# A change to a kernel

A Trainium2 kernel in Tile for eight cores. Each change is traced through the code before it is run; then its result is given, and at the end why.

## The inputs

From the reference program:

~~~python
D_MODEL = 1024
BATCH = 1
SEQ = 512
DEPTH = 2
N_MIXERS = 4
RMS_EPS = 1e-6
LN_EPS = 1e-5
SSD_EXPAND = 2
SSD_D_INNER = SSD_EXPAND * D_MODEL
SSD_HEAD_DIM = 64
SSD_N_HEADS = SSD_D_INNER // SSD_HEAD_DIM
SSD_N_GROUPS = 8
SSD_HEADS_PER_GROUP = SSD_N_HEADS // SSD_N_GROUPS
SSD_D_STATE = 128
SSD_CONV = 4
SSD_CHUNK = 128
SSD_BC_DIM = SSD_N_GROUPS * SSD_D_STATE
SSD_CONV_DIM = SSD_D_INNER + 2 * SSD_BC_DIM
SSD_IN_DIM = SSD_D_INNER + SSD_CONV_DIM + SSD_N_HEADS
CONF_WIDTH = D_MODEL
CONF_KERNEL = 31
LRU_WIDTH = 1280
LRU_BLOCK = 256
LRU_N_BLOCKS = LRU_WIDTH // LRU_BLOCK
LRU_CONV = 4
LRU_C = 8.0
SGU_CHUNK = 128
SGU_FFN = 4 * D_MODEL
SGU_HALF = SGU_FFN // 2
SGU_GROUPS = 8
SGU_GROUP_DIM = SGU_HALF // SGU_GROUPS
FFN_HIDDEN = 2816
FFN_CONV = 3
kernel_name = 'hybrid_interleaved_ssd_conformer_rglru_gmlp'
_first_inputs = setup_float32
_narrow_inputs = setup_float32
~~~

The reference program's inputs, by name, type and shape, before any split over the cores:

~~~text
x: bfloat16 [1, 512, 1024]
norm_mix: bfloat16 [2, 1024]
norm_ffn: bfloat16 [2, 1024]
norm_final: bfloat16 [1024]
a_in_proj: bfloat16 [1, 1024, 6176]
a_conv_w: bfloat16 [1, 4, 4096]
a_conv_b: bfloat16 [1, 4096]
a_dt_bias: bfloat16 [1, 32]
a_log: bfloat16 [1, 32]
a_d_skip: bfloat16 [1, 32]
a_norm: bfloat16 [1, 2048]
a_out_proj: bfloat16 [1, 2048, 1024]
b_pw1_w: bfloat16 [1, 1024, 2048]
b_pw1_b: bfloat16 [1, 2048]
b_dw_w: bfloat16 [1, 31, 1024]
b_dw_b: bfloat16 [1, 1024]
b_ln_g: bfloat16 [1, 1024]
b_ln_b: bfloat16 [1, 1024]
b_pw2_w: bfloat16 [1, 1024, 1024]
b_pw2_b: bfloat16 [1, 1024]
c_in_w: bfloat16 [0, 1024, 2560]
c_in_b: bfloat16 [0, 2560]
c_conv_w: bfloat16 [0, 4, 1280]
c_conv_b: bfloat16 [0, 1280]
c_ga_w: bfloat16 [0, 5, 256, 256]
c_ga_b: bfloat16 [0, 5, 256]
c_gx_w: bfloat16 [0, 5, 256, 256]
c_gx_b: bfloat16 [0, 5, 256]
c_lambda: bfloat16 [0, 1280]
c_out_w: bfloat16 [0, 1280, 1024]
c_out_b: bfloat16 [0, 1024]
d_in_w: bfloat16 [0, 1024, 4096]
d_in_b: bfloat16 [0, 4096]
d_ln_g: bfloat16 [0, 2048]
d_ln_b: bfloat16 [0, 2048]
d_sp_w: bfloat16 [0, 8, 128, 128]
d_sp_b: bfloat16 [0, 8, 128]
d_out_w: bfloat16 [0, 2048, 1024]
d_out_b: bfloat16 [0, 1024]
f_up_w: bfloat16 [2, 1024, 5632]
f_conv_w: bfloat16 [2, 3, 5632]
f_conv_b: bfloat16 [2, 5632]
f_down_w: bfloat16 [2, 2816, 1024]
~~~

## The kernel

This version passes the check below.

~~~python
from concourse import mybir
import concourse.bass as bass
A = mybir.AluOpType
F = mybir.ActivationFunctionType
MESH = ("core_a", "core_b", "hbm")
def input_shard_spec():
    return {
        "a_out_proj": (None, MESH, None),
        "f_down_w": (None, MESH, None),
        "a_dt_bias": (None, MESH),
        "a_log": (None, MESH),
        "a_d_skip": (None, MESH),
        "a_norm": (None, MESH),
        "b_dw_w": (None, None, MESH),
        "b_dw_b": (None, MESH),
    }
def kernel(tc, ins, outs):
    nc = tc.nc
    bf, f32 = mybir.dt.bfloat16, mybir.dt.float32
    V, S, G, T = nc.vector, nc.scalar, nc.gpsimd, nc.tensor
    ds = bass.ds
    out = outs[0]
    GRP = [list(range(8))]
    W = 256
    x = ins["x"][0]
    pid = nc.partition_id()
    with tc.sbuf_pool(name="wp", bufs=1) as wp, tc.sbuf_pool(name="tp", bufs=2) as tp, \
            tc.psum_pool(name="pm", bufs=7) as pm, tc.psum_pool(name="pk", bufs=1) as pk, tc.manual_schedule():
        def wt(name, shape, dt=bf, tag=None):
            return wp.tile(shape, dt, name=name, tag=tag or name)
        def mm_ps():
            return pm.tile([128, 512], f32, name="mm")
        def sm_ps():
            return pm.tile([128, 512], f32, name="mm")
        def tr_ps():
            return pm.tile([128, 1024], bf, name="mm")
        def bc(ap, shape):
            return ap.to_broadcast(shape)
        xall = wt("xall", [128, 4, 1024], tag="shA")
        xt = [xall[:, i, :] for i in range(4)]
        xo = wt("xo", [64, 1024])
        nm_nat = wt("nm_nat", [10, 128])
        gbc = wt("gbc", [128, 1024])
        cv_nat = wt("cv_nat", [5, 512])
        p_nat = wt("p_nat", [83, 128])
        f_nat = wt("f_nat", [16, 352])
        al = wt("al", [128, 4])
        dtb = wt("dtb", [128, 4])
        dk = wt("dk", [128, 4])
        w_x = wt("w_x", [128, 8, 256], tag="shB0")
        w_b = wt("w_b", [128, 8, 128])
        w_c = wt("w_c", [128, 8, 128])
        w_z = wt("w_z", [128, 8, 256], tag="shB1")
        w_dt = wt("w_dt", [128, 8, 4])
        w_o = wt("w_o", [128, 2, 1024])
        w_up = [[wt(f"w_up0{v}", [128, 8, 352]) for v in range(2)], None]
        w_dn = [wt("w_dn0", [128, 3, 1024]), None]
        w_p2 = wt("w_p2", [128, 8, 1024])
        ident = wt("ident", [128, 128])
        identf = wt("identf", [32, 32], f32)
        ones = wt("ones", [128, 512])
        onesf = wt("onesf", [32, 128], f32)
        oinv = wt("oinv", [128, 128])
        U = wt("U", [128, 128])
        mneg = wt("mneg", [128, 128])
        mhalf = wt("mhalf", [128, 4], f32)
        V.memset(ones[:], 1.0)
        G.affine_select(out=ident[:], in_=ones[:, 0:128], pattern=[[-1, 128]], compare_op=A.is_equal,
                        fill=0.0, base=0, channel_multiplier=1)
        V.memset(p_nat[:], 0.0)
        V.memset(onesf[:], 1.0)
        V.memset(mhalf[:], -0.5)
        G.affine_select(out=U[:], in_=ones[:, 0:128], pattern=[[1, 128]], compare_op=A.is_ge,
                        fill=0.0, base=0, channel_multiplier=-1)
        V.memset(oinv[:], 1.0 / 1024.0)
        Q = nc.sync
        ip = ins["a_in_proj"][0]
        cw, cb_ = ins["a_conv_w"][0], ins["a_conv_b"]
        def wload(q, dst, src, c0, n):
            return q.dma_start(out=dst, in_=src[:, ds(c0, n)].rearrange("(t p) c -> p t c", p=128))
        for i in range(4):
            Q.dma_start(out=xt[i], in_=x[128 * i:128 * i + 128, :])
        S.dma_start(out=gbc[:], in_=ins["norm_mix"][0].partition_broadcast(128))
        G.dma_start(out=dtb[:], in_=ins["a_dt_bias"][0].partition_broadcast(128))
        G.dma_start(out=al[:], in_=ins["a_log"][0].partition_broadcast(128))
        G.dma_start(out=cv_nat[0:4, 256:384], in_=cw[:, ds(pid * 128 + 2048, 128)])
        G.dma_start(out=cv_nat[0:4, 384:512], in_=cw[:, ds(pid * 128 + 3072, 128)])
        G.dma_start(out=cv_nat[0:4, 0:256], in_=cw[:, ds(pid * 256, 256)])
        wload(Q, w_dt[:], ip, pid * 4 + 6144, 4)
        wload(Q, w_b[:], ip, pid * 128 + 4096, 128)
        wload(Q, w_c[:], ip, pid * 128 + 5120, 128)
        Q.dma_start(out=cv_nat[4:5, 0:256], in_=cb_[:, ds(pid * 256, 256)])
        Q.dma_start(out=cv_nat[4:5, 256:384], in_=cb_[:, ds(pid * 128 + 2048, 128)])
        Q.dma_start(out=cv_nat[4:5, 384:512], in_=cb_[:, ds(pid * 128 + 3072, 128)])
        wload(Q, w_x[:], ip, pid * 256 + 2048, 256)
        wload(Q, w_z[:], ip, pid * 256, 256)
        Q.dma_start(out=dk[:], in_=ins["a_d_skip"][0].partition_broadcast(128))
        Q.dma_start(out=nm_nat[0:8, :], in_=ins["norm_mix"][1].rearrange("(t p) -> t p", p=128))
        Q.dma_start(out=nm_nat[8:10, :], in_=ins["a_norm"][0].rearrange("(r p) -> r p", p=128))
        Q.dma_start(out=w_o[:], in_=ins["a_out_proj"][0].rearrange("(t p) c -> p t c", p=128))
        for b in range(2):
            Q.dma_start(out=xo[32 * b:32 * b + 32, :], in_=x[ds(pid * 32 + 256 * b, 32), :])
        def fcol(l, v, k):
            return 6 * v + 3 * l + k if k < 3 else 12 + 2 * v + l
        def ffn_loads(l):
            fu, fd = ins["f_up_w"][l], ins["f_down_w"][l]
            for v in range(2):
                wload(Q, w_up[l][v][:], fu, pid * 352 + 2816 * v, 352)
            Q.dma_start(out=w_dn[l][:, 0:2, :], in_=fd[0:256, :].rearrange("(t p) c -> p t c", p=128))
            Q.dma_start(out=w_dn[l][0:96, 2, :], in_=fd[256:352, :])
        ffn_loads(0)
        for v in range(2):
            for l in range(2):
                Q.dma_start(out=f_nat[6 * v + 3 * l:6 * v + 3 * l + 3, :], in_=ins["f_conv_w"][l][:, ds(pid * 352 + 2816 * v, 352)])
            Q.dma_start(out=f_nat[12 + 2 * v:14 + 2 * v, :], in_=ins["f_conv_b"][:, ds(pid * 352 + 2816 * v, 352)])
        Q.dma_start(out=p_nat[0:16, :], in_=ins["norm_ffn"].rearrange("l (t p) -> (l t) p", p=128))
        Q.dma_start(out=p_nat[16:24, :], in_=ins["norm_final"].rearrange("(t p) -> t p", p=128))
        Q.dma_start(out=p_nat[24:32, :], in_=ins["b_pw2_b"][0].rearrange("(t p) -> t p", p=128))
        Q.dma_start(out=p_nat[32:40, :], in_=ins["b_ln_g"][0].rearrange("(t p) -> t p", p=128))
        Q.dma_start(out=p_nat[40:48, :], in_=ins["b_ln_b"][0].rearrange("(t p) -> t p", p=128))
        Q.dma_start(out=p_nat[48:50, :], in_=ins["b_pw1_b"][0].rearrange("(v c) -> v c", v=2)[:, ds(pid * 128, 128)])
        Q.dma_start(out=p_nat[50:81, :], in_=ins["b_dw_w"][0])
        Q.dma_start(out=p_nat[82:83, :], in_=ins["b_dw_b"][:, :])
        Q.dma_start(out=w_p2[:], in_=ins["b_pw2_w"][0].rearrange("(t p) c -> p t c", p=128))
        NE = 9
        ex = {}
        for b in range(2):
            ex["ys", b] = wt(f"r_ys{b}", [128, 8, 256])
            ex["sq", b] = wt(f"r_sq{b}", [128, 8, 32])
            ex["r1", b] = wt(f"r_r1{b}", [128, 8, 32], f32)
            ex["u1", b] = wt(f"r_u1{b}", [128, 8, 256])
            ex["f1", b] = wt(f"r_f1{b}", [128, 8, 256])
            ex["u2", b] = wt(f"r_u2{b}", [128, 8, 256])
            ex["cf", b] = wt(f"r_cf{b}", [128, 8, 32])
        bufs = list(ex.values())
        for b in range(2):
            ex["u3", b] = ex["u1", b]
            ex["f2", b] = ex["f1", b]
            ex["o", b] = ex["u2", b]
            ex["r3", b] = ex["r1", b]
        keys = list(ex)
        with tc.collective(replica_groups=GRP, shared_outs=[t_[:] for t_ in bufs], sems=len(keys)) as cc:
            sem = {k: cc.sems[i] for i, k in enumerate(keys)}
            def ag(key, src):
                n = cc.remote_dma_broadcast_einops(ex[key][:], src, remote_sem=sem[key], repeat="R p f -> S p R f")
                cc.wait_inc(sem[key], n, acquire=[ex[key][:]])
            def a2a(key, src):
                o = ex[key][:]
                n = cc.remote_dma_broadcast_einops(o, src, remote_sem=sem[key], rearrange="R p S f -> S p R f")
                cc.wait_inc(sem[key], n, acquire=[ex[key][:]])
            keep = pk.tile([128, 512], f32, name="keep")
            def warm(n):
                for _ in range(n):
                    T.matmul(keep[:], lhsT=ident[:], rhs=ones[:], start=True, stop=True)
            def run(main, *sides, every=1):
                sides = list(sides)
                for i, _ in enumerate(main):
                    if i % every == every - 1:
                        for sd_ in sides:
                            next(sd_, None)
                for sd_ in sides:
                    for _ in sd_:
                        pass
            def chain(*gens):
                for g_ in gens:
                    yield from g_
            def sums(p, lhs):
                for i, l_ in enumerate(lhs):
                    T.matmul(p[0:32, 0:1], lhsT=l_, rhs=ones[:, 0:1], start=(i == 0), stop=(i == len(lhs) - 1))
            def rstd_diag(p, scale, eps):
                v = tp.tile([32, 1], f32, name="rv")
                V.tensor_scalar(v[:], p[0:32, 0:1], scale, eps, A.mult, A.add)
                r = tp.tile([32, 1], f32, name="rr")
                G.tensor_tensor(r[:], v[:], mhalf[0:32, 0:1], A.pow)
                d_ = tp.tile([32, 32], f32, name="rd")
                V.tensor_scalar(d_[:], identf[:], r[:], None, A.mult)
                return d_
            def spread(p, d_):
                T.matmul(p[:, 32:64], lhsT=onesf[:], rhs=d_[:], start=True, stop=True)
                return p[:, 32:64]
            def k8(t_):
                return t_.rearrange("p (k e) -> p k e", k=8)
            def norm_steps(b, gcol, finish):
                sq = tp.tile([128, 8, 32], bf, name="nsq")
                S.activation(sq[:], h[b][:], F.Square)
                hg = tp.tile([128, 8, 32], f32, name="hg")
                G.tensor_tensor(hg[:], h[b][:], bc(gcol.unsqueeze(2), [128, 8, 32]), A.mult)
                yield
                p = sm_ps()
                sums(p, [sq[:, k, :] for k in range(8)])
                d_ = rstd_diag(p, 1.0 / 1024.0, 1e-6)
                yield
                r = spread(p, d_)
                u = tp.tile([128, 8, 32], bf, name="nu")
                V.tensor_tensor(u[:], hg[:], bc(r.unsqueeze(1), [128, 8, 32]), A.mult)
                finish(u)
                yield
            def send_u(key):
                def f(u):
                    ag(key, u[:].rearrange("p k e -> p (k e)"))
                return f
            def norm_late_steps(b, gcol, ukey, rkey):
                u = tp.tile([128, 8, 32], bf, name="nu")
                V.tensor_tensor(u[:], h[b][:], bc(gcol.unsqueeze(2), [128, 8, 32]), A.mult)
                ag((ukey, b), u[:].rearrange("p k e -> p (k e)"))
                sq = tp.tile([128, 8, 32], bf, name="nsq")
                S.activation(sq[:], h[b][:], F.Square)
                yield
                p = sm_ps()
                sums(p, [sq[:, k, :] for k in range(8)])
                d_ = rstd_diag(p, 1.0 / 1024.0, 1e-6)
                yield
                r = spread(p, d_)
                rs = tp.tile([128, 32], f32, name="nrs")
                V.tensor_copy(rs[:], r)
                ag((rkey, b), rs[:])
                yield
            def reduce8(key, n):
                p = sm_ps()
                rc = ex[key]
                for r in range(8):
                    T.matmul(p[:, 0:n], lhsT=ident[:], rhs=rc[:, r, :], start=(r == 0), stop=(r == 7))
                return p
            def uview(key):
                return ex[key][:].rearrange("p r (k e) -> p r k e", k=8)
            def resid_steps(key, b, gcol, finish):
                p = reduce8((key, b), 256)
                V.tensor_tensor(h[b][:], k8(p[:, 0:256]), h[b][:], A.add)
                yield from norm_steps(b, gcol, finish)
            rsy = {}
            def ssd_rstd_steps(b):
                q = sm_ps()
                sums(q, [ex["sq", b][:, i, :] for i in range(8)])
                d_ = rstd_diag(q, 1.0 / 2048.0, 1e-6)
                yield
                r = spread(q, d_)
                rsy[b] = tp.tile([128, 32], f32, name="rsy")
                V.tensor_copy(rsy[b][:], r)
                yield
            def ssd_resid_steps(b):
                p = reduce8(("ys", b), 256)
                yt2 = tp.tile([128, 8, 32], f32, name="yt2")
                V.tensor_tensor(yt2[:], k8(p[:, 0:256]), bc(rsy[b][:].unsqueeze(1), [128, 8, 32]), A.mult)
                V.tensor_tensor(h[b][:], h[b][:], yt2[:], A.add)
                yield from norm_late_steps(b, g_ffn[0], "u1", "r1")
            S.preload_act_table_set("natural_log_exp_and_others")
            u0all = wt("u0all", [128, 2, 8, 256], tag="shC")
            u0 = [u0all[:, b] for b in range(2)]
            ss0 = [wt(f"ss0{b}", [128, 2], f32) for b in range(2)]
            r0 = [wt(f"r0{b}", [128, 2], f32) for b in range(2)]
            junk = wt("junk", [128, 1024], tag="snd0")
            junkv = wt("junkv", [128, 1024], tag="snd1")
            S.activation(junk[:], xt[0], F.Square, accum_out=ss0[0][:, 0:1])
            V.scalar_tensor_tensor(junkv[:], xt[1], 1.0, xt[1], A.mult, A.mult, accum_out=ss0[0][:, 1:2])
            S.activation(junk[:], xt[2], F.Square, accum_out=ss0[1][:, 0:1])
            S.activation(junk[:], xt[3], F.Square, accum_out=ss0[1][:, 1:2])
            def rstd0(b):
                v0 = tp.tile([128, 2], f32, name="v0")
                V.tensor_scalar(v0[:], ss0[b][:], 1.0 / 1024.0, 1e-6, A.mult, A.add)
                G.tensor_tensor(r0[b][:], v0[:], mhalf[:, 0:2], A.pow)
            def scale_g(i):
                V.tensor_tensor(xt[i], xt[i], gbc[:], A.mult)
            def xpose(i):
                b = i // 2
                xg = wt(f"xg{i}", [128, 1024], tag=f"fdg{i % 2}")
                V.tensor_scalar(xg[:], xt[i], r0[b][:, i % 2:i % 2 + 1], None, A.mult)
                t2_ = [tr_ps(), tr_ps()]
                for k in range(8):
                    T.transpose(t2_[k // 4][:, 128 * (k % 4):128 * (k % 4) + 128], xg[:, 128 * k:128 * k + 128], ident[:])
                o = u0[b][:, :, 128 * (i % 2):128 * (i % 2) + 128]
                S.activation(o[:, 0:4, :], t2_[0][:, 0:512].rearrange("p (k s) -> p k s", k=4), F.Copy)
                V.tensor_copy(o[:, 4:8, :], t2_[1][:, 0:512].rearrange("p (k s) -> p k s", k=4))
            pdt = sm_ps()
            def dt_mm(c):
                b = c // 2
                for k in range(8):
                    T.matmul(pdt[:, 4 * c:4 * c + 4], lhsT=u0[b][:, k, 128 * (c % 2):128 * (c % 2) + 128],
                             rhs=w_dt[:, k, :], start=(k == 0), stop=(k == 7))
            rstd0(0)
            scale_g(0)
            scale_g(1)
            V.tensor_copy(identf[:], ident[0:32, 0:32])
            V.tensor_scalar(mneg[:], U[:], 30000.0, -30000.0, A.mult, A.add)
            warm(13)
            xpose(0)
            warm(2)
            xpose(1)
            rstd0(1)
            scale_g(2)
            scale_g(3)
            rawt = wt("rawt", [128, 4, 3 + 512])
            G.memset(rawt[:, :, 0:3], 0.0)
            wsel = [lambda k: w_x[:, k, 0:128], lambda k: w_x[:, k, 128:256], lambda k: w_b[:, k, :], lambda k: w_c[:, k, :]]
            def in_pair(b, i0):
                p = mm_ps()
                for e in range(2):
                    for k in range(8):
                        T.matmul(p[:, W * e:W * e + W], lhsT=wsel[i0 + e](k), rhs=u0[b][:, k, :], start=(k == 0), stop=(k == 7))
                V.tensor_copy(rawt[:, i0:i0 + 2, 3 + W * b:3 + W * b + W], p[:].rearrange("p (e t) -> p e t", e=2))
            cvp = wt("cvp", [128, 4, 5], f32)
            dg = wt("dg", [128, 16, 128])
            Dc = wt("Dc", [128, 2], f32)
            gn = wt("gn", [128, 10], f32)
            def conv_params():
                t1 = tr_ps()
                for i in range(4):
                    T.transpose(t1[:, 8 * i:8 * i + 5], cv_nat[:, 128 * i:128 * i + 128], ident[0:5, 0:5])
                V.tensor_copy(cvp[:], t1[:, 0:32].rearrange("p (i k) -> p i k", i=4)[:, :, 0:5])
                for i in (2, 3, 0, 1):
                    G.tensor_tensor(dg[:, 4 * i:4 * i + 4, :], bc(ident[:].unsqueeze(1), [128, 4, 128]),
                                    bc(cvp[:, i, 0:4].unsqueeze(2), [128, 4, 128]), A.mult)
            dt_mm(0)
            dt_mm(1)
            warm(3)
            xpose(2)
            warm(2)
            xpose(3)
            dt_mm(2)
            dt_mm(3)
            conv_params()
            ea = wt("ea", [128, 4], f32)
            S.activation(ea[:], al[:], F.Exp)
            dv = wt("dv", [128, 4, 4], f32)
            V.tensor_tensor(dv[:], pdt[:, 0:16].rearrange("p (c j) -> p c j", c=4),
                            bc(dtb[:].unsqueeze(1), [128, 4, 4]), A.add)
            dn = wt("dn", [128, 4, 4], f32)
            V.scalar_tensor_tensor(dn[:], dv[:], -1.0, dv[:], A.mult, A.min)
            de = wt("de", [128, 4, 4], f32)
            S.activation(de[:], dn[:], F.Exp)
            dl = wt("dl", [128, 4, 4], f32)
            S.activation(dl[:], de[:], F.Ln, bias=1.0)
            dts = wt("dts", [128, 4, 4], f32)
            V.scalar_tensor_tensor(dts[:], dv[:], 0.0, dl[:], A.max, A.add)
            dA = wt("dA", [128, 4, 4], f32)
            V.scalar_tensor_tensor(dA[:], dts[:], -1.0, bc(ea[:].unsqueeze(1), [128, 4, 4]), A.mult, A.mult)
            dh = wt("dh", [128, 16])
            V.tensor_copy(dh[:], dA[:].rearrange("p c j -> p (c j)"))
            in_pair(0, 2)
            nacs = wt("nacs", [128, 16], f32)
            Eall = wt("Eall", [128, 4, 4, 128], tag="shD")
            Ee = [Eall[:, c] for c in range(4)]
            Ll = [wt(f"Ll{c}", [128, 4, 128]) for c in range(4)]
            def decay(c):
                R = mm_ps()
                for j in range(4):
                    q = 4 * c + j
                    T.matmul(R[:, 128 * j:128 * j + 128], lhsT=bc(dh[:, q:q + 1], [128, 128]), rhs=U[:], start=True, stop=True)
                Rv = R[:].rearrange("p (j t) -> p j t", j=4)
                Rm = tp.tile([128, 4, 128], f32, name="Rm")
                for j in range(4):
                    V.scalar_tensor_tensor(Rm[:, j, :], Rv[:, j, :], nacs[:, 4 * c + j:4 * c + j + 1], mneg[:], A.add, A.add)
                if c > 0:
                    S.activation(Ee[c], Rv, F.Exp)
                S.activation(Ll[c][:], Rm[:], F.Exp)
            pac = sm_ps()
            T.matmul(pac[:, 0:16], lhsT=U[:], rhs=dh[:], start=True, stop=True)
            V.tensor_scalar(nacs[:], pac[:, 0:16], -1.0, None, A.mult)
            decay(0)
            decay(1)
            in_pair(0, 0)
            decay(2)
            decay(3)
            V.tensor_copy(Dc[0:64, :], dk[0:64, 0:4:2])
            V.tensor_copy(Dc[64:128, :], dk[64:128, 1:4:2])
            in_pair(1, 2)
            in_pair(1, 0)
            act = [[wt(f"xbc{i}{b}", [128, W]) for b in range(2)] for i in range(4)]
            zs = [wt(f"zs{b}", [128, 2, W]) for b in range(2)]
            def conv_pair(b, i0):
                p = mm_ps()
                for e in range(2):
                    i = i0 + e
                    for k in range(4):
                        T.matmul(p[:, W * e:W * e + W], lhsT=dg[:, 4 * i + k, :], rhs=rawt[:, i, W * b + k:W * b + k + W], start=(k == 0), stop=(k == 3))
                for e in range(2):
                    i = i0 + e
                    S.activation(act[i][b][:], p[:, W * e:W * e + W], F.Silu, bias=cvp[:, i, 4:5])
            def z_pair(b):
                p = mm_ps()
                for i in range(2):
                    for k in range(8):
                        T.matmul(p[:, W * i:W * i + W], lhsT=w_z[:, k, 128 * i:128 * i + 128], rhs=u0[b][:, k, :], start=(k == 0), stop=(k == 7))
                S.activation(zs[b][:], p[:].rearrange("p (e t) -> p e t", e=2), F.Silu)
            conv_pair(0, 2)
            conv_pair(0, 0)
            t0 = tr_ps()
            T.transpose(t0[:, 0:10], nm_nat[:], ident[0:10, 0:10])
            V.tensor_copy(gn[:], t0[:, 0:10])
            for t in range(2):
                V.tensor_scalar(w_o[:, t, :], w_o[:, t, :], gn[:, 8 + t:9 + t], None, A.mult)
            St = wt("St", [128, 4, 64], f32)
            state = {}
            def core_a(c):
                b, cs = c // 2, slice(128 * (c % 2), 128 * (c % 2) + 128)
                BT, CT = act[2][b][:, cs], act[3][b][:, cs]
                pcb = sm_ps()
                T.matmul(pcb[:, 0:128], lhsT=BT, rhs=CT, start=True, stop=True)
                ptx = tr_ps()
                if c < 3:
                    T.transpose(ptx[:, 256:384], BT, ident[:])
                T.transpose(ptx[:, 0:128], act[0][b][:, cs], ident[:])
                T.transpose(ptx[:, 128:256], act[1][b][:, cs], ident[:])
                cbm = tp.tile([128, 128], bf, name="cbm")
                S.activation(cbm[:], pcb[:, 0:128], F.Copy)
                M = tp.tile([128, 4, 128], bf, name="M")
                V.tensor_tensor(M[:], Ll[c][:], bc(cbm[:].unsqueeze(1), [128, 4, 128]), A.mult)
                xd = tp.tile([128, 4, 64], bf, name="xd")
                V.tensor_tensor(xd[:], ptx[:, 0:256].rearrange("p (j e) -> p j e", j=4),
                                bc(dts[:, c, :].unsqueeze(2), [128, 4, 64]), A.mult)
                CE = Bn = xw = None
                if c < 3:
                    Bn = tp.tile([128, 128], bf, name="Bn")
                    S.activation(Bn[:], ptx[:, 256:384], F.Copy)
                    xw = tp.tile([128, 4, 64], bf, name="xw")
                    V.tensor_tensor(xw[:], xd[:], bc(Ll[c][:, :, 127:128], [128, 4, 64]), A.mult)
                if c > 0:
                    CE = tp.tile([128, 4, 128], bf, name="CE")
                    V.tensor_tensor(CE[:], Ee[c], bc(CT.unsqueeze(1), [128, 4, 128]), A.mult)
                state[c] = (M, xd, CE, Bn, xw)
            def core_s(c):
                M, xd, CE, Bn, xw = state[c]
                pst = sm_ps()
                T.matmul(pst[:, 0:256], lhsT=Bn[:], rhs=xw[:].rearrange("p j e -> p (j e)"), start=True, stop=True)
                psv = pst[:, 0:256].rearrange("p (j e) -> p j e", j=4)
                Sb = tp.tile([128, 4, 64], bf, name="Sb")
                if c == 0:
                    V.tensor_copy(Sb[:], psv)
                    V.tensor_copy(St[:], psv)
                else:
                    sd_ = tp.tile([128, 4, 64], f32, name="sd")
                    V.tensor_tensor(sd_[:], St[:], bc(Ee[c][:, :, 127:128], [128, 4, 64]), A.mult)
                    V.tensor_tensor(Sb[:], sd_[:], psv, A.add)
                    if c < 2:
                        V.tensor_tensor(St[:], sd_[:], psv, A.add)
                state["S", c + 1] = Sb
            def core_y(c, pyv):
                cs = slice(128 * (c % 2), 128 * (c % 2) + 128)
                M, xd, CE, Bn, xw = state[c]
                for j in range(4):
                    o = pyv[64 * (j % 2):64 * (j % 2) + 64, j // 2, cs]
                    T.matmul(o, lhsT=xd[:, j, :], rhs=M[:, j, :], start=True, stop=(c == 0))
                    if c > 0:
                        T.matmul(o, lhsT=state["S", c][:, j, :], rhs=CE[:, j, :], start=False, stop=True)
            def y_out(b, pyv):
                snd = wt(f"s_ys{b}", [128, 8, 8, 32], tag=f"snd{b}")
                yg, sq = [], []
                for i in range(2):
                    yd = tp.tile([128, W], bf, name="yd")
                    V.scalar_tensor_tensor(yd[:], act[i][b][:], Dc[:, i:i + 1], pyv[:, i, :], A.mult, A.add)
                    g_ = tp.tile([128, W], bf, name=f"yg{i}")
                    V.tensor_tensor(g_[:], yd[:], zs[b][:, i, :], A.mult)
                    q_ = tp.tile([128, W], bf, name=f"ysq{i}")
                    S.activation(q_[:], g_[:], F.Square)
                    yg.append(g_)
                    sq.append(q_)
                sqs = tp.tile([128, W], bf, name="sqs")
                V.tensor_tensor(sqs[:], sq[0][:], sq[1][:], A.add)
                a2a(("sq", b), sqs[:].rearrange("p (s e) -> p s e", s=8))
                yield
                for d2 in range(4):
                    p = mm_ps()
                    for e in range(2):
                        d = 2 * d2 + e
                        for t in range(2):
                            T.matmul(p[:, W * e:W * e + W], lhsT=w_o[:, t, 128 * d:128 * d + 128], rhs=yg[t][:], start=(t == 0), stop=(t == 1))
                    o = snd[:, :, 2 * d2:2 * d2 + 2, :].rearrange("p s d e -> p d s e")
                    i_ = p[:].rearrange("p (d s e) -> p d s e", d=2, s=8)
                    if d2 % 2 == 0:
                        S.activation(o, i_, F.Copy)
                    else:
                        V.tensor_copy(o, i_)
                    if d2 == 3:
                        a2a(("ys", b), snd[:].rearrange("p s d e -> p s (d e)"))
                    yield
            core_a(0)
            core_a(1)
            z_pair(0)
            py0 = mm_ps()
            pyv0 = py0[:].rearrange("p (a t) -> p a t", a=2)
            core_s(0)
            core_y(0, pyv0)
            conv_pair(1, 2)
            core_y(1, pyv0)
            core_s(1)
            yo = y_out(0, pyv0)
            next(yo)
            conv_pair(1, 0)
            core_a(2)
            for _ in yo:
                pass
            core_a(3)
            yr = ssd_rstd_steps(0)
            next(yr)
            z_pair(1)
            pc = wt("pc", [128, 83], f32)
            t2 = tr_ps()
            T.transpose(t2[:, 0:83], p_nat[:], ident[0:83, 0:83])
            V.tensor_copy(pc[:], t2[:, 0:83])
            fc = wt("fc", [128, 3, 16], f32)
            t3 = tr_ps()
            for m in range(3):
                mp = 128 if m < 2 else 96
                T.transpose(t3[0:mp, 16 * m:16 * m + 16], f_nat[:, 128 * m:128 * m + mp], ident[0:16, 0:16])
            V.tensor_copy(fc[:, 0:2, :], t3[:, 0:32].rearrange("p (m k) -> p m k", m=2))
            V.tensor_copy(fc[0:96, 2, :], t3[0:96, 32:48])
            g_ffn = [pc[:, 0:8], pc[:, 8:16]]
            g_fin, p2b, lng, lnb = pc[:, 16:24], pc[:, 24:32], pc[:, 32:40], pc[:, 40:48]
            h = [wt(f"h{b}", [128, 8, 32], f32) for b in range(2)]
            t4 = tr_ps()
            for k in range(8):
                T.transpose(t4[:, 64 * k:64 * k + 64], xo[:, 128 * k:128 * k + 128], ident[0:64, 0:64])
            for b in range(2):
                V.tensor_copy(h[b][:], t4[:, 0:512].rearrange("p (k s) -> p k s", k=8)[:, :, 32 * b:32 * b + 32])
            next(yr)
            py1 = mm_ps()
            pyv1 = py1[:].rearrange("p (a t) -> p a t", a=2)
            core_s(2)
            core_y(2, pyv1)
            rs0 = ssd_resid_steps(0)
            next(rs0)
            core_y(3, pyv1)
            fdg = [wt(f"fdgd{l}", [128, 3, 3, 128], tag=f"fdg{l}") for l in range(2)]
            def make_fdg(l):
                for m in range(3):
                    mp = 128 if m < 2 else 96
                    V.tensor_tensor(fdg[l][0:mp, m], bc(ident[0:mp, :].unsqueeze(1), [mp, 3, 128]),
                                    bc(fc[0:mp, m, fcol(l, 0, 0):fcol(l, 0, 0) + 3].unsqueeze(2), [mp, 3, 128]), A.mult)
            yo = y_out(1, pyv1)
            next(yo)
            next(rs0)
            next(yo)
            next(yo)
            make_fdg(0)
            for _ in rs0:
                pass
            for _ in yo:
                pass
            w_p1 = wt("w_p1", [128, 2, 8, 128], tag="shD")
            w_p1a, w_p1g = w_p1[:, 0], w_p1[:, 1]
            p1 = ins["b_pw1_w"][0]
            wload(nc.sync, w_p1a, p1, pid * 128, 128)
            wload(nc.sync, w_p1g, p1, pid * 128 + 1024, 128)
            w_up[1] = [wt(f"w_up1{v}", [128, 8, 352], tag=f"shB{v}") for v in range(2)]
            w_dn[1] = wt("w_dn1", [128, 3, 1024], tag="shA")
            ffn_loads(1)
            frs = {}
            def ffn_steps(l, ukey, rkey, fkey, b):
                if b == 0:
                    frs[l] = [wt(f"fr{l}{m}", [128, 2, 2 + 512], tag=f"fr{m}") for m in range(3)]
                    for m in range(3):
                        G.memset(frs[l][m][:, :, 0:2], 0.0)
                fr = frs[l]
                uv = uview((ukey, b))
                rr_ = ex[rkey, b][:]
                res = [None] * 3
                val = [None] * 3
                def col(m, v, k):
                    mp = 128 if m < 2 else 96
                    return fc[0:mp, m, fcol(l, v, k):fcol(l, v, k) + 1]
                def scaled(m, vs, p):
                    mp = 128 if m < 2 else 96
                    n = len(vs)
                    V.tensor_tensor(fr[m][0:mp, vs[0]:vs[0] + n, 2 + W * b:2 + W * b + W].rearrange("p v (r e) -> p v r e", r=8),
                                    p[0:mp, 0:n * W].rearrange("p (v r e) -> p v r e", v=n, r=8),
                                    bc(rr_[0:mp].unsqueeze(1), [mp, n, 8, 32]), A.mult)
                def value(m):
                    mp = 128 if m < 2 else 96
                    rr = fr[m][0:mp, 1, :]
                    a0 = tp.tile([128, W], bf, name="fa0")
                    V.tensor_scalar(a0[0:mp, :], rr[:, 2 + W * b:2 + W * b + W], col(m, 1, 2), col(m, 1, 3), A.mult, A.add)
                    a1 = tp.tile([128, W], bf, name="fa1")
                    V.scalar_tensor_tensor(a1[0:mp, :], rr[:, 1 + W * b:1 + W * b + W], col(m, 1, 1), a0[0:mp, :], A.mult, A.add)
                    a2 = tp.tile([128, W], bf, name="fa2")
                    V.scalar_tensor_tensor(a2[0:mp, :], rr[:, W * b:W * b + W], col(m, 1, 0), a1[0:mp, :], A.mult, A.add)
                    val[m] = a2
                def up(m):
                    mp = 128 if m < 2 else 96
                    p = mm_ps()
                    for i, v in enumerate((0, 1) if m < 2 else (1, 0)):
                        if i == 1 and m > 0:
                            gate(m - 1)
                        if m == 2 and i == 1:
                            p = mm_ps()
                        o = W * v if m < 2 else 0
                        po = p[0:mp, o:o + W].rearrange("p (r e) -> p r e", r=8)
                        for k in range(8):
                            T.matmul(po, lhsT=w_up[l][v][:, k, 128 * m:128 * m + mp], rhs=uv[:, :, k, :], start=(k == 0), stop=(k == 7))
                        yield
                        if m == 2:
                            scaled(m, [v], p)
                            if v == 1:
                                value(m)
                    if m < 2:
                        scaled(m, [0, 1], p)
                        value(m)
                def gate(m):
                    mp = 128 if m < 2 else 96
                    pq = mm_ps()
                    for k in range(3):
                        T.matmul(pq[0:mp, 0:W], lhsT=fdg[l][0:mp, m, k, 0:mp], rhs=fr[m][0:mp, 0, W * b + k:W * b + k + W], start=(k == 0), stop=(k == 2))
                    sg = tp.tile([128, W], bf, name="fsg")
                    S.activation(sg[0:mp, :], pq[0:mp, 0:W], F.Silu, bias=col(m, 0, 3))
                    av = tp.tile([128, W], bf, name=f"fav{m}")
                    V.tensor_tensor(av[0:mp, :], sg[0:mp, :], val[m][0:mp, :], A.mult)
                    res[m] = av
                yield from up(0)
                yield from up(1)
                yield from up(2)
                snd = wt(f"s_{fkey}{b}", [128, 8, 8, 32], tag=f"snd{b}")
                pd = [mm_ps() for _ in range(4)]
                def down(d2, ms):
                    for e in range(2):
                        d = 2 * d2 + e
                        for m in ms:
                            mp = 128 if m < 2 else 96
                            T.matmul(pd[d2][:, W * e:W * e + W], lhsT=w_dn[l][0:mp, m, 128 * d:128 * d + 128], rhs=res[m][0:mp, :],
                                     start=(m == 0 and e == 0), stop=(m == 2 and e == 1))
                for d2 in range(4):
                    down(d2, (0,))
                gate(2)
                yield
                for d2 in range(4):
                    down(d2, (1,))
                yield
                for d2 in range(4):
                    down(d2, (2,))
                    o = snd[:, :, 2 * d2:2 * d2 + 2, :].rearrange("p s d e -> p d s e")
                    i_ = pd[d2][:].rearrange("p (d s e) -> p d s e", d=2, s=8)
                    if d2 % 2 == 0:
                        S.activation(o, i_, F.Copy)
                    else:
                        V.tensor_copy(o, i_)
                a2a((fkey, b), snd[:].rearrange("p s d e -> p s (d e)"))
                yield
            dwd = wt("dwd", [128, 4, 8, 32])
            dwp = wt("dwp", [128, 4, 8])
            id4 = wt("id4", [128, 32])
            gx = [wt(f"gx{g}", [128, 30 + 512], tag=f"gx{g}") for g in range(4)]
            def dwd_steps():
                yield
                make_fdg(1)
                yield
                for g in range(4):
                    G.memset(gx[g][:], 0.0)
                    for sh in range(4):
                        G.tensor_copy(dwp[32 * sh:32 * sh + 32, g, :], pc[32 * g:32 * g + 32, 50 + sh:50 + sh + 29:4])
                V.tensor_tensor(id4[:], ident[:, 0:32], ident[:, 32:64], A.add)
                V.tensor_tensor(id4[:], id4[:], ident[:, 64:96], A.add)
                V.tensor_tensor(id4[:], id4[:], ident[:, 96:128], A.add)
                yield
                V.tensor_tensor(dwd[:].rearrange("p g q c -> p (g q) c"), bc(id4[:].unsqueeze(1), [128, 32, 32]),
                                bc(dwp[:].rearrange("p g q -> p (g q)").unsqueeze(2), [128, 32, 32]), A.mult)
                yield
            def u2_send(b):
                def f(u):
                    send_u(("u2", b))(u)
                    G.tensor_tensor(h[b][:], h[b][:], bc(p2b.unsqueeze(2), [128, 8, 32]), A.add)
                return f
            warm(9)
            run(ffn_steps(0, "u1", "r1", "f1", 0), chain(ssd_rstd_steps(1), ssd_resid_steps(1)), dwd_steps())
            run(ffn_steps(0, "u1", "r1", "f1", 1), chain(iter([None] * 2), resid_steps("f1", 0, gn[:, 0:8], u2_send(0))))
            hb = wt("hb", [128, 1], f32)
            V.tensor_scalar(hb[:], pc[:, 49:50], 0.5, None, A.mult)
            def conf_steps(b):
                uv = uview(("u2", b))
                for v, w_ in ((0, w_p1g), (1, w_p1a)):
                    p = mm_ps()
                    po = p[:, 0:W].rearrange("p (r e) -> p r e", r=8)
                    for k in range(8):
                        T.matmul(po, lhsT=w_[:, k, :], rhs=uv[:, :, k, :], start=(k == 0), stop=(k == 7))
                    if v == 0:
                        th = tp.tile([128, W], bf, name="th")
                        S.activation(th[:], p[:, 0:W], F.Tanh, bias=hb[:], scale=0.5)
                        sg = tp.tile([128, W], bf, name="csg")
                        V.tensor_scalar(sg[:], th[:], 0.5, 0.5, A.mult, A.add)
                    else:
                        gl = tp.tile([128, W], bf, name="gl")
                        V.scalar_tensor_tensor(gl[:], p[:, 0:W], pc[:, 48:49], sg[:], A.add, A.mult)
                    yield
                n_ = 0
                for g in range(4):
                    for sh in range(4):
                        o = gx[g][32 * sh:32 * sh + 32, 30 + W * b - sh:30 + W * b - sh + W]
                        if n_ % 3 == 2:
                            S.activation(o, gl[32 * g:32 * g + 32, :], F.Copy)
                        else:
                            V.tensor_copy(o, gl[32 * g:32 * g + 32, :])
                        n_ += 1
                yield
                q = mm_ps()
                for k in range(8):
                    for g in range(4):
                        T.matmul(q[32 * g:32 * g + 32, 0:W], lhsT=dwd[:, g, k, :], rhs=gx[g][:, W * b + 4 * k:W * b + 4 * k + W], start=(k == 0), stop=(k == 7))
                yield
                cs_ = wt(f"s_cf{b}", [128, 8, 32])
                S.activation(cs_[:].rearrange("p s e -> p (s e)"), q[:, 0:W], F.Identity, bias=pc[:, 82:83])
                a2a(("cf", b), cs_[:])
                yield
            def ln_steps(b):
                rc = ex["cf", b]
                pmn = sm_ps()
                for k in range(8):
                    T.matmul(pmn[:, 0:32], lhsT=oinv[:], rhs=rc[:, k, :], start=(k == 0), stop=(k == 7))
                xc = tp.tile([128, 8, 32], f32, name="xc")
                V.scalar_tensor_tensor(xc[:], bc(pmn[:, 0:32].unsqueeze(1), [128, 8, 32]), -1.0, rc[:], A.mult, A.add)
                sq = tp.tile([128, 8, 32], bf, name="nsq")
                S.activation(sq[:], xc[:], F.Square)
                xg = tp.tile([128, 8, 32], f32, name="hg")
                G.tensor_tensor(xg[:], xc[:], bc(lng.unsqueeze(2), [128, 8, 32]), A.mult)
                yield
                q = sm_ps()
                sums(q, [sq[:, k, :] for k in range(8)])
                d_ = rstd_diag(q, 1.0 / 1024.0, 1e-5)
                yield
                r = spread(q, d_)
                xr = tp.tile([128, 8, 32], f32, name="yt2")
                V.tensor_tensor(xr[:], xg[:], bc(r.unsqueeze(1), [128, 8, 32]), A.mult)
                xb = tp.tile([128, 8, 32], f32, name="yt2")
                V.tensor_tensor(xb[:], xr[:], bc(lnb.unsqueeze(2), [128, 8, 32]), A.add)
                si = tp.tile([128, 8, 32], bf, name="si")
                S.activation(si[:], xb[:], F.Silu)
                yield
                p = mm_ps()
                for d in range(8):
                    for k in range(8):
                        T.matmul(p[:, 32 * d:32 * d + 32], lhsT=w_p2[:, k, 128 * d:128 * d + 128], rhs=si[:, k, :], start=(k == 0), stop=(k == 7))
                V.tensor_tensor(h[b][:], k8(p[:, 0:256]), h[b][:], A.add)
                yield from norm_late_steps(b, g_ffn[1], "u3", "r3")
            run(conf_steps(0), chain(iter([None]), resid_steps("f1", 1, gn[:, 0:8], u2_send(1))))
            run(conf_steps(1), chain(iter([None]), ln_steps(0)))
            warm(9)
            run(ffn_steps(1, "u3", "r3", "f2", 0), ln_steps(1))
            def final_steps(b):
                p = reduce8(("f2", b), 256)
                V.tensor_tensor(h[b][:], k8(p[:, 0:256]), h[b][:], A.add)
                sq = tp.tile([128, 8, 32], bf, name="nsq")
                S.activation(sq[:], h[b][:], F.Square)
                u = tp.tile([128, 8, 32], bf, name="nu")
                V.tensor_tensor(u[:], h[b][:], bc(g_fin.unsqueeze(2), [128, 8, 32]), A.mult)
                yield
                q = sm_ps()
                sums(q, [sq[:, k, :] for k in range(8)])
                v = tp.tile([128, 1], f32, name="fv")
                for i in range(4):
                    V.tensor_scalar(v[32 * i:32 * i + 32, :], q[0:32, 0:1], 1.0 / 1024.0, 1e-6, A.mult, A.add)
                r = tp.tile([128, 1], f32, name="frs")
                G.tensor_tensor(r[:], v[:], mhalf[:, 0:1], A.pow)
                pt_ = tr_ps()
                for k in range(8):
                    T.transpose(pt_[32 * (k // 2):32 * (k // 2) + 32, 128 * (k % 2):128 * (k % 2) + 128], u[:, k, :], ident[:])
                yield
                so = wt(f"s_o{b}", [128, 256])
                V.tensor_scalar(so[:], pt_[:, 0:256], r[:], None, A.mult)
                ag(("o", b), so[:])
                yield
            run(ffn_steps(1, "u3", "r3", "f2", 1), chain(iter([None] * 2), final_steps(0)))
            warm(9)
            for _ in final_steps(1):
                pass
        for b in range(2):
            for q in range(4):
                (nc.sync if q % 2 == 0 else S).dma_start(
                    out=out[0][256 * b:256 * b + 256, 256 * q:256 * q + 256].rearrange("(r s) e -> s r e", r=8),
                    in_=ex["o", b][32 * q:32 * q + 32, :, :])
~~~

## The check

Each version is built for the chip and then run in the instruction-level simulator with its race detector on. The run must end, and the outputs must be finite and agree with the reference within bounds. A version can fail by a data race, a semaphore race, a deadlock, NaN or inf, wrong values, a read of memory that it has not written, or a refusal by the build. The simulator fills memory that was never written with NaN and refuses most reads of bytes that still belong to an earlier tile. Tile gives a tile its slot at its first write; tiles of one tag take their slots in the order in which the code first writes them, while other ready work may be reordered; a deadlock over slots is found when the kernel is built. The race detector takes semaphore waits and drains, with what follows from them, as order. Queue order serves between TensorE's matmuls and transposes, except in the row-tile case below; on another engine it does not order a compute instruction's write after an earlier compute instruction's read, whatever the distance. It also counts as data races, when nothing orders them, two engines on one PSUM bank and 32-partition quadrant, reads included; two matmuls from different row tiles of one tiling mode into one bank and quadrant; and two Pool instructions in which different Q7 cores both read or both write the same 16 partitions, the cores being counted from each operand's start partition. A wait on an engine's compute instruction covers its earlier compute instructions. Most reads of SBUF or PSUM bytes last written under another tensor's name are refused, padding included.

## Change 1, to the kernel above

~~~diff
--- before.py
+++ after.py
@@ -108,7 +108,6 @@
                 wload(Q, w_up[l][v][:], fu, pid * 352 + 2816 * v, 352)
             Q.dma_start(out=w_dn[l][:, 0:2, :], in_=fd[0:256, :].rearrange("(t p) c -> p t c", p=128))
             Q.dma_start(out=w_dn[l][0:96, 2, :], in_=fd[256:352, :])
-        ffn_loads(0)
         for v in range(2):
             for l in range(2):
                 Q.dma_start(out=f_nat[6 * v + 3 * l:6 * v + 3 * l + 3, :], in_=ins["f_conv_w"][l][:, ds(pid * 352 + 2816 * v, 352)])
@@ -121,6 +120,7 @@
         Q.dma_start(out=p_nat[48:50, :], in_=ins["b_pw1_b"][0].rearrange("(v c) -> v c", v=2)[:, ds(pid * 128, 128)])
         Q.dma_start(out=p_nat[50:81, :], in_=ins["b_dw_w"][0])
         Q.dma_start(out=p_nat[82:83, :], in_=ins["b_dw_b"][:, :])
+        ffn_loads(0)
         Q.dma_start(out=w_p2[:], in_=ins["b_pw2_w"][0].rearrange("(t p) c -> p t c", p=128))
         NE = 9
         ex = {}
@@ -364,6 +364,32 @@
             V.tensor_copy(Dc[64:128, :], dk[64:128, 1:4:2])
             in_pair(1, 2)
             in_pair(1, 0)
+            pc = wt("pc", [128, 83], f32)
+            t2 = tr_ps()
+            T.transpose(t2[:, 0:83], p_nat[:], ident[0:83, 0:83])
+            V.tensor_copy(pc[:], t2[:, 0:83])
+            fc = wt("fc", [128, 3, 16], f32)
+            t3 = tr_ps()
+            for m in range(3):
+                mp = 128 if m < 2 else 96
+                T.transpose(t3[0:mp, 16 * m:16 * m + 16], f_nat[:, 128 * m:128 * m + mp], ident[0:16, 0:16])
+            V.tensor_copy(fc[:, 0:2, :], t3[:, 0:32].rearrange("p (m k) -> p m k", m=2))
+            V.tensor_copy(fc[0:96, 2, :], t3[0:96, 32:48])
+            g_ffn = [pc[:, 0:8], pc[:, 8:16]]
+            g_fin, p2b, lng, lnb = pc[:, 16:24], pc[:, 24:32], pc[:, 32:40], pc[:, 40:48]
+            h = [wt(f"h{b}", [128, 8, 32], f32) for b in range(2)]
+            t4 = tr_ps()
+            for k in range(8):
+                T.transpose(t4[:, 64 * k:64 * k + 64], xo[:, 128 * k:128 * k + 128], ident[0:64, 0:64])
+            for b in range(2):
+                V.tensor_copy(h[b][:], t4[:, 0:512].rearrange("p (k s) -> p k s", k=8)[:, :, 32 * b:32 * b + 32])
+            fdg = [wt(f"fdgd{l}", [128, 4, 3, 128], tag=f"fdg{l}") for l in range(2)]
+            def make_fdg(l):
+                for i, (m, v) in enumerate(((0, 0), (1, 0), (2, 0), (2, 1))):
+                    mp = 128 if m < 2 else 96
+                    V.tensor_tensor(fdg[l][0:mp, i], bc(ident[0:mp, :].unsqueeze(1), [mp, 3, 128]),
+                                    bc(fc[0:mp, m, fcol(l, v, 0):fcol(l, v, 0) + 3].unsqueeze(2), [mp, 3, 128]), A.mult)
+            make_fdg(0)
             act = [[wt(f"xbc{i}{b}", [128, W]) for b in range(2)] for i in range(4)]
             zs = [wt(f"zs{b}", [128, 2, W]) for b in range(2)]
             def conv_pair(b, i0):
@@ -485,54 +511,28 @@
             yo = y_out(0, pyv0)
             next(yo)
             conv_pair(1, 0)
-            core_a(2)
             for _ in yo:
                 pass
+            core_a(2)
             core_a(3)
             yr = ssd_rstd_steps(0)
             next(yr)
             z_pair(1)
-            pc = wt("pc", [128, 83], f32)
-            t2 = tr_ps()
-            T.transpose(t2[:, 0:83], p_nat[:], ident[0:83, 0:83])
-            V.tensor_copy(pc[:], t2[:, 0:83])
-            fc = wt("fc", [128, 3, 16], f32)
-            t3 = tr_ps()
-            for m in range(3):
-                mp = 128 if m < 2 else 96
-                T.transpose(t3[0:mp, 16 * m:16 * m + 16], f_nat[:, 128 * m:128 * m + mp], ident[0:16, 0:16])
-            V.tensor_copy(fc[:, 0:2, :], t3[:, 0:32].rearrange("p (m k) -> p m k", m=2))
-            V.tensor_copy(fc[0:96, 2, :], t3[0:96, 32:48])
-            g_ffn = [pc[:, 0:8], pc[:, 8:16]]
-            g_fin, p2b, lng, lnb = pc[:, 16:24], pc[:, 24:32], pc[:, 32:40], pc[:, 40:48]
-            h = [wt(f"h{b}", [128, 8, 32], f32) for b in range(2)]
-            t4 = tr_ps()
-            for k in range(8):
-                T.transpose(t4[:, 64 * k:64 * k + 64], xo[:, 128 * k:128 * k + 128], ident[0:64, 0:64])
-            for b in range(2):
-                V.tensor_copy(h[b][:], t4[:, 0:512].rearrange("p (k s) -> p k s", k=8)[:, :, 32 * b:32 * b + 32])
             next(yr)
             py1 = mm_ps()
             pyv1 = py1[:].rearrange("p (a t) -> p a t", a=2)
             core_s(2)
             core_y(2, pyv1)
+            core_y(3, pyv1)
+            yo = y_out(1, pyv1)
+            next(yo)
             rs0 = ssd_resid_steps(0)
             next(rs0)
-            core_y(3, pyv1)
-            fdg = [wt(f"fdgd{l}", [128, 3, 3, 128], tag=f"fdg{l}") for l in range(2)]
-            def make_fdg(l):
-                for m in range(3):
-                    mp = 128 if m < 2 else 96
-                    V.tensor_tensor(fdg[l][0:mp, m], bc(ident[0:mp, :].unsqueeze(1), [mp, 3, 128]),
-                                    bc(fc[0:mp, m, fcol(l, 0, 0):fcol(l, 0, 0) + 3].unsqueeze(2), [mp, 3, 128]), A.mult)
-            yo = y_out(1, pyv1)
+            next(yo)
             next(yo)
             next(rs0)
             next(yo)
-            next(yo)
-            make_fdg(0)
-            for _ in rs0:
-                pass
+            next(rs0)
             for _ in yo:
                 pass
             w_p1 = wt("w_p1", [128, 2, 8, 128], tag="shD")
@@ -588,20 +588,26 @@
                         yield
                         if m == 2:
                             scaled(m, [v], p)
-                            if v == 1:
-                                value(m)
                     if m < 2:
                         scaled(m, [0, 1], p)
                         value(m)
-                def gate(m):
+                def tap(m, v):
                     mp = 128 if m < 2 else 96
                     pq = mm_ps()
                     for k in range(3):
-                        T.matmul(pq[0:mp, 0:W], lhsT=fdg[l][0:mp, m, k, 0:mp], rhs=fr[m][0:mp, 0, W * b + k:W * b + k + W], start=(k == 0), stop=(k == 2))
+                        T.matmul(pq[0:mp, 0:W], lhsT=fdg[l][0:mp, m + v, k, 0:mp], rhs=fr[m][0:mp, v, W * b + k:W * b + k + W], start=(k == 0), stop=(k == 2))
+                    return pq
+                def gate(m):
+                    mp = 128 if m < 2 else 96
+                    vq = tap(m, 1) if m == 2 else None
+                    pq = tap(m, 0)
                     sg = tp.tile([128, W], bf, name="fsg")
                     S.activation(sg[0:mp, :], pq[0:mp, 0:W], F.Silu, bias=col(m, 0, 3))
                     av = tp.tile([128, W], bf, name=f"fav{m}")
-                    V.tensor_tensor(av[0:mp, :], sg[0:mp, :], val[m][0:mp, :], A.mult)
+                    if m == 2:
+                        V.scalar_tensor_tensor(av[0:mp, :], vq[0:mp, 0:W], col(m, 1, 3), sg[0:mp, :], A.add, A.mult)
+                    else:
+                        V.tensor_tensor(av[0:mp, :], sg[0:mp, :], val[m][0:mp, :], A.mult)
                     res[m] = av
                 yield from up(0)
                 yield from up(1)
@@ -636,14 +642,16 @@
             dwp = wt("dwp", [128, 4, 8])
             id4 = wt("id4", [128, 32])
             gx = [wt(f"gx{g}", [128, 30 + 512], tag=f"gx{g}") for g in range(4)]
+            for g in range(4):
+                G.memset(gx[g][:], 0.0)
             def dwd_steps():
                 yield
                 make_fdg(1)
                 yield
                 for g in range(4):
-                    G.memset(gx[g][:], 0.0)
                     for sh in range(4):
-                        G.tensor_copy(dwp[32 * sh:32 * sh + 32, g, :], pc[32 * g:32 * g + 32, 50 + sh:50 + sh + 29:4])
+                        S.activation(dwp[32 * sh:32 * sh + 32, g, :], pc[32 * g:32 * g + 32, 50 + sh:50 + sh + 29:4], F.Copy)
+                    yield
                 V.tensor_tensor(id4[:], ident[:, 0:32], ident[:, 32:64], A.add)
                 V.tensor_tensor(id4[:], id4[:], ident[:, 64:96], A.add)
                 V.tensor_tensor(id4[:], id4[:], ident[:, 96:128], A.add)
@@ -726,8 +734,11 @@
                         T.matmul(p[:, 32 * d:32 * d + 32], lhsT=w_p2[:, k, 128 * d:128 * d + 128], rhs=si[:, k, :], start=(k == 0), stop=(k == 7))
                 V.tensor_tensor(h[b][:], k8(p[:, 0:256]), h[b][:], A.add)
                 yield from norm_late_steps(b, g_ffn[1], "u3", "r3")
-            run(conf_steps(0), chain(iter([None]), resid_steps("f1", 1, gn[:, 0:8], u2_send(1))))
-            run(conf_steps(1), chain(iter([None]), ln_steps(0)))
+            c0, c1 = conf_steps(0), conf_steps(1)
+            q1 = resid_steps("f1", 1, gn[:, 0:8], u2_send(1))
+            l0 = ln_steps(0)
+            for g_ in (c0, c0, q1, c0, q1, c0, q1, l0, l0, l0, c1, c1, c1, l0, l0, c1, l0):
+                next(g_)
             warm(9)
             run(ffn_steps(1, "u3", "r3", "f2", 0), ln_steps(1))
             def final_steps(b):
~~~

### Trace

1. The diff, hunk by hunk.
   - `ffn_loads(0)` moves below the `p_nat` and `f_nat` loads on the sync queue; same buffers.
   - The block making `pc`, `fc`, `h` (PSUM tiles `t2`, `t3`, `t4`, tag "mm") moves up to just after `in_pair(1, 0)`. `fdgd{l}` becomes [128, 4, 3, 128], tags fdg0/fdg1. `make_fdg` writes four entries, and `make_fdg(0)` runs here.
   - `core_a(2)` moves behind the end of `y_out(0)`; `core_y(3)` and the first step of `y_out(1)` move before `rs0`; `rs0` gets three explicit `next` calls.
   - `value(2)` goes; `tap` is new; `gate(2)` uses two PSUM tiles and a `scalar_tensor_tensor`.
   - The `gx` memsets move out of `dwd_steps`; the `dwp` copies go from GpSimd to ScalarE, with a yield per group.
   - Two `run` calls of the conformer become a fixed list of 17 `next` calls over `c0`, `c1`, `q1`, `l0`.

2. Moved loads. The destinations are unchanged. `w_up[0]` and `w_dn[0]` are first read in `ffn_steps(0, ...)`, far below. The transpose of `p_nat` reads rows 0..82: row 81 comes from `V.memset(p_nat[:], 0.0)`, the others from DMAs that still precede it. This closes.

3. Moved block. `T.transpose(t4[:, 64 * k:64 * k + 64], xo[...], ...)` reads `xo`, loaded at the top. `t3` is read on 128 rows for columns 0:32 and on 0:96 for 32:48, exactly what the three transposes write. `pdt` and `pac` have had their readers, so at most a few of the seven "mm" slots are busy. Names: `pc`, `fc`, `h`, `g_ffn` and `lng` are used only later. This closes.

4. Does tag fdg0 still hold `xg2` when `make_fdg(0)` writes it? `xg2` is last read by the transposes in `xpose(2)`, emitted earlier, so the slot can be released. fdg1 goes from `xg3` to `fdgd1` inside `dwd_steps` in the same way.

5. Space. Both fdg slots grow from 2304 to 3072 bytes, 1536 in all. Pool wp, in bytes with 32-byte padding:
   - inputs and constants through `mhalf`: 70656;
   - exchange buffers: 2 × 18432 = 36864, giving 107520;
   - `u0all` 8192, `ss0`/`r0` 128, snd0/snd1 8192, fdg0/fdg1 6144, giving 130176;
   - `rawt` 4128, `cvp` 96, `dg` 4096, `Dc`, `gn` and `ea` 128, the six dt tiles 384, `dh` 32, `nacs` 64, shD 4096, `Ll` 4096, giving 147296;
   - `act` 4096, `zs` 2048, `St` 512, `pc` 352, `fc` 192, `h` 2048, giving 156544;
   - `fr` 6240, `dwd`/`dwp`/`id4` 2176, `gx` 4352, `hb` 32, `s_cf` 1024, `s_o` 1024, giving 171392.

   One set of tp tags is 20512, and two bufs make 41024. The total is 212416. The Trainium skill's SBUF page gives about 208 KiB usable, which is 212992. The sum fits by 576 bytes. With any unseen constant tile this could tip over, but the printed lines do not show one.

6. Reordered SSD steps. `M`, `xd` and `CE` have two bufs; chunks 0 and 1 are read in `core_y(0)` and `core_y(1)`, emitted before `core_a(2)`. `Sb` for chunk 3 is written in `core_s(2)`, before `core_y(3)`. `rsy[0]` is set by the second `next(yr)`, before `next(rs0)`.
   - `rs0` has three yields, all in `norm_late_steps`. Call 1 sends u1, call 2 makes `d_`, call 3 sends r1. Three calls are made, so nothing is left out.
   - `y_out` has five yields; four calls and then the `for` finish it, so `a2a(("ys", b), ...)` is emitted. This closes.

7. `gate(2)`. `tap(2, 1)` reads `fdg[l][0:96, 3]`, filled from (2, 1) in `make_fdg`, and `fr[2][0:96, 1, ...]`, written by `scaled(2, [1], p)` since `up(2)` takes v=1 first. The shifts k = 0..2 start at column W*b+k, matching the taps of `value`. The final instruction has one PSUM tensor input, `vq`, and one SBUF input, `sg`, which the PSUM page allows.
   - Slots: four `pd`, `vq` and `pq` make six, plus at most one tile that a side generator holds across a yield, `p` or `pt_`. That is seven of seven, with all readers emitted before the next request. No cycle.

8. `dwp` copies. For sh=3 the columns are 53, 57, ..., 81: eight values, all within `pc`'s 83. All start partitions are multiples of 32. ScalarE may read and write SBUF, and `V.tensor_tensor(dwd...)` follows with Tile's dependency. The extra yields only lengthen a side that `run` drains. The `gx` memsets still precede the copies into `gx`. This closes.

9. The fixed list: `(c0, c0, q1, c0, q1, c0, q1, l0, l0, l0, c1, c1, c1, l0, l0, c1, l0)`. Does each generator get enough calls?
   - `q1` (`resid_steps`): three yields through `norm_steps`, and u2 is sent in the third. It is called three times. Enough.
   - `l0` (`ln_steps`): yields after `xg`, after `d_` and after `si`, then three in `norm_late_steps`; six. It is called 3 + 2 + 1 = 6 times. Enough.
   - `c0` (`conf_steps`): the `for v, w_` loop yields twice, then once after the `gx` copies, once after the `q` matmuls, and once after `a2a(("cf", b), cs_[:])`; five. It is called at positions 1, 2, 4 and 6, so four times.
   - `c1`: positions 11, 12, 13 and 16, so four times again.

10. What does the fourth call leave undone? It runs `q = mm_ps()` and the 32 depthwise matmuls and stops at the yield below them. The code after that yield is `cs_ = wt(f"s_cf{b}", ...)`, `S.activation(cs_[:]..., q[:, 0:W], ...)` and `a2a(("cf", b), cs_[:])`. No other line advances `c0` or `c1`; the old `run` drained its main generator by `for i, _ in enumerate(main)`, and that is gone. So neither "cf" exchange nor its `wait_inc` is emitted, for b=0 or b=1.

11. Who reads the buffer? `ln_steps(0)` has `rc = ex["cf", b]` and `T.matmul(pmn[:, 0:32], lhsT=oinv[:], rhs=rc[:, k, :], ...)`, then the `scalar_tensor_tensor` into `xc`. `r_cf0` and `r_cf1` have their own tags in a bufs=1 pool, and no other key aliases them; u3, f2, o and r3 reuse other buffers. The only writer anywhere is `a2a(("cf", b), ...)`. The bytes were never written on any core, so the first `pmn` matmul reads unwritten memory.

12. Could it appear as a hang instead? The missing `wait_inc` goes with its missing send, so no one waits on that semaphore. NaN from the fill would follow only after the unwritten read itself. The depthwise PSUM tile `q` without a reader does not block its slot by any printed line.

13. Weighing: the missing fifth call of `c0` is certain on every schedule and is met at the first matmul of `ln_steps(0)`. The 576-byte space margin is only a possible build refusal. The forecast is a read of `r_cf0` that was never written; NaN reported on the way is the nearest alternative.

Verdict before the run: it reads memory that it has not written, or goes out of bounds (chance of passing: 3 in 100).

### Result

The version read memory that it had not written, or went out of bounds.

~~~text
concourse.bass_interp.WorkerFailure: Worker process crashed during simulation: 1 (exit code 1), 2 (exit code 1), 3 (exit code 1), 4 (exit code 1), 5 (exit code 1), 6 (exit code 1), 7 (exit code 1), 8 (exit code 1)
Worker 1 raised RuntimeError: Attempt to read data for sbuf tensor r_cf0_199 (id: 40) accessed memory that's uninitialized
(The other workers' errors are in this exception's `raised`, and on stderr.)
~~~

## Trying a fix

Steps 9 to 11 found this. `r_cf0_199` (id: 40) is the tensor of `ex["cf", 0]`, which no send fills because `c0` gets four calls of five; worker 1's message repeats that. This repair supplies both fifth calls, `c1` included, each ahead of its `ln_steps` reader.

~~~diff
--- before.py
+++ after.py
@@ -738,5 +738,5 @@
             q1 = resid_steps("f1", 1, gn[:, 0:8], u2_send(1))
             l0 = ln_steps(0)
-            for g_ in (c0, c0, q1, c0, q1, c0, q1, l0, l0, l0, c1, c1, c1, l0, l0, c1, l0):
+            for g_ in (c0, c0, q1, c0, q1, c0, q1, c0, l0, l0, l0, c1, c1, c1, l0, l0, c1, l0, c1):
                 next(g_)
             warm(9)
~~~

The fifth `c0` emits the "cf" exchange before the first `l0`; the fifth `c1` does so before `ln_steps(1)` starts. `q1` still sends u2 before `c1` reads it. Each `q` stays open over one step of another generator, with few of seven slots busy, and no SBUF tile is new to the pool's declared total. The later feed-forward, with six tiles in `gate(2)` and one side tile, has not been simulated yet and is the main remaining risk, beside reuse of exchange buffers. Chance of passing: 88 in 100.

The patched version was refused by the build.

~~~text
ValueError: Not enough space for pool "tp" with 40.0625 kb per partition, max_allocated=0 in MemoryType.SB. There was 39.96875 kb per partition left
Pool allocated at kernel.py:27
~~~

### A second try, on top of the first

The first try's cause stands, but its patch fell short: the build now refuses before any simulation. The message wants 40.0625 kb for pool "tp", 41024 bytes, and has 39.96875 kb left, 40928 bytes: 96 too few. The fifth calls of `c0` and `c1` reach `cs_ = wt(f"s_cf{b}", [128, 8, 32])` for the first time, two tags of 512 bytes in `wp` that the failing version never requested. The change's fourth entry in `fdgd{l}` had added 2 × 768 bytes, which sets off the shortage. A repair must free at least 96 bytes. `s_cf{b}` and `s_o{b}` are both 512 bytes per partition; the first is done once its "cf" send has read it, long before `so` is written, so one tag can serve both, and the value taps keep their entry.

~~~diff
--- before.py
+++ after.py
@@ -701,5 +701,5 @@
                         T.matmul(q[32 * g:32 * g + 32, 0:W], lhsT=dwd[:, g, k, :], rhs=gx[g][:, W * b + 4 * k:W * b + 4 * k + W], start=(k == 0), stop=(k == 7))
                 yield
-                cs_ = wt(f"s_cf{b}", [128, 8, 32])
+                cs_ = wt(f"s_cf{b}", [128, 8, 32], tag=f"s_o{b}")
                 S.activation(cs_[:].rearrange("p s e -> p (s e)"), q[:, 0:W], F.Identity, bias=pc[:, 82:83])
                 a2a(("cf", b), cs_[:])
~~~

Two 512-byte tags go, so 40928 + 1024 = 41952 bytes are left for the 41024 that `tp` needs, 928 to spare. `so` waits for the "cf" send to finish with its slot, as the `snd{b}` sends already do, and is written whole before its own send. No cycle forms, since that send depends on nothing final. The conformer order and the seven "mm" slots in the second layer still have to hold in their first complete simulation. Chance of passing: 88 in 100.

The patched version passed the check.

The passing run bears out the shared tag and both fifth calls together; neither hunk was proved alone, and the patched version was not run on a chip. The patch cures the missing sends and the shortage. It gives up separate slots: `s_o{b}` waits for the "cf" send. Tag `snd{b}` was another, untried place. The first try's "no SBUF tile is new to the pool's declared total" is false of the total that the build takes: both `s_cf{b}` tags were new to it, though the sum in step 5 had counted them.

## Why change 1 failed

Code behind a generator's last reached yield is never traced, so a tile that it would request takes no space and a send that it would make does not exist. The first half comes from the code; that unwritten bytes are refused is the checker's rule. In the first kernel the same yields were harmless, because `run` drained its main generator with `for i, _ in enumerate(main)`.

The first fault hid a second. All of `wp` and both bufs of `tp` must fit in one partition, and the build enforces it. With all its tiles requested, the change is too large; before it, `fdgd{l}` had three entries and left 1536 bytes more.

A chip would be harmed by the first fault too: by the code the convolution result never reaches any core's `r_cf0`, so the layer norm would use whatever lay there (not run).

The trace in hindsight. The forecast was right. Steps 9 and 10 decided it by counting yields against calls; step 11 named the buffer and its first reader. Recounted: `q1` gets 3 calls for 3 yields, `l0` 6 for 6, `c0` and `c1` 4 for 5; the depthwise matmuls are 8 × 4 = 32.

Step 5 is wrong in its margin. Its sum, 171392 + 41024 = 212416, counts the 1024 bytes of `s_cf0` and `s_cf1`, which the failing version never requested; that is why that version was built. Once they were requested, the build was 96 bytes short, so the margin of 576 was 672 too large; the printed lines do not show where the 672 bytes lie. The 41024 for `tp` agrees with the message. The patched version gives back 1024 bytes.

Step 7 names the tile that a side holds across a yield as `p` or `pt_`, but `ssd_rstd_steps` and `ln_steps` hold `q` there; it is still one tile at a time, so the count of seven stands. Steps 9 to 11, which decide, hold. Step 12 closed the reader-less tile `q` by "any printed line"; that the failing version reached the simulator settles that no slot cycle stopped its build.

To carry over. When a draining loop over generators is replaced by a fixed list of `next` calls, count each generator's yields against its calls, and see that the last call passes every write and send that a later reader needs. Code that is never reached requests no tiles either, so after mending the count, check the space again.
